# # Strassen weight sums moved to a separate buffer for part of the units, with the low/high split steps of the first-layer FFN reordered on the Vector and Scalar engines

A Trainium2 kernel in raw Bass, reviewed for correctness before it was run.

## The reference

~~~python
import jax, jax.numpy as jnp
from jax import lax
import numpy as np
D_MODEL = 1024
BATCH = 1
SEQ = 512
DEPTH = 2
DEC_BATCH = 8
DEC_SEQ = 16
PAST_LEN = 256
CHUNK = 64
N_EVEN = (DEPTH + 1) // 2
N_ODD = DEPTH // 2
POOL_WINDOWS = (2, 4, 8, 16)
N_POOL_GROUPS = len(POOL_WINDOWS)
D_POOL = D_MODEL // 2
POOL_GROUP = D_POOL // N_POOL_GROUPS
POOL_HIST = max(POOL_WINDOWS) - 1
SG_CHUNK = 128
D_SG = D_MODEL // 2
SG_HEADS = 4
SG_HEAD = D_SG // SG_HEADS
D_IN_EVEN = D_POOL + 2 * D_SG
GLA_HEADS = 4
GLA_DK = D_MODEL // 2 // GLA_HEADS
GLA_DV = D_MODEL // GLA_HEADS
GLA_GATE_RANK = 16
GLA_TAU = 16.0
D_QK = GLA_HEADS * GLA_DK
D_V = GLA_HEADS * GLA_DV
D_IN_ODD = 2 * D_QK + 2 * D_V + GLA_GATE_RANK
D_FF = -(-8 * D_MODEL // (3 * 256)) * 256
EPS = 1e-6
kernel_name = "streaming_pool_sgmlp_gla_hybrid_step"
def rms_norm(x, g):
    xf = x.astype(jnp.float32)
    y = xf * lax.rsqrt(jnp.mean(xf * xf, axis=-1, keepdims=True) + EPS)
    return (y * g.astype(jnp.float32)).astype(x.dtype)
def layer_norm(x, g, b):
    xf = x.astype(jnp.float32)
    mu = jnp.mean(xf, axis=-1, keepdims=True)
    var = jnp.mean(jnp.square(xf - mu), axis=-1, keepdims=True)
    y = (xf - mu) * lax.rsqrt(var + EPS) * g.astype(jnp.float32) + b.astype(jnp.float32)
    return y.astype(x.dtype)
def pool_mixer(a, hist, start, w_pool, pool_scale):
    B, L, _ = a.shape
    full = jnp.concatenate([hist.astype(a.dtype), a], axis=1)
    cs = jnp.cumsum(full.astype(jnp.float32), axis=1)
    cs = jnp.concatenate([jnp.zeros_like(cs[:, :1]), cs], axis=1)
    pos = start + jnp.arange(L)
    hi = cs[:, POOL_HIST + 1:]
    outs = []
    for gi, w in enumerate(POOL_WINDOWS):
        sl = slice(gi * POOL_GROUP, (gi + 1) * POOL_GROUP)
        lo = cs[:, POOL_HIST + 1 - w:POOL_HIST + 1 - w + L, sl]
        cnt = jnp.minimum(w, pos + 1).astype(jnp.float32)
        outs.append((hi[..., sl] - lo) / cnt[None, :, None])
    pooled = jnp.concatenate(outs, axis=-1) - a.astype(jnp.float32)
    pooled = pooled.reshape(B, L, N_POOL_GROUPS, POOL_GROUP)
    y = jnp.einsum('blgc,gcd->blgd', pooled, w_pool.astype(jnp.float32)).reshape(B, L, D_POOL)
    y = y * pool_scale.astype(jnp.float32)
    return y.astype(a.dtype), full[:, -POOL_HIST:]
def spatial_gate(u, v, w_s, b_s):
    B, L, _ = u.shape
    n = max(L // SG_CHUNK, 1)
    c = L // n
    mask = jnp.tril(jnp.ones((c, c), dtype=bool))
    w = jnp.where(mask[None], w_s[:, :c, :c], 0.0)
    vh = v.reshape(B, n, c, SG_HEADS, SG_HEAD)
    mixed = jnp.einsum('hts,bnshd->bnthd', w, vh)
    mixed = mixed + jnp.transpose(b_s[:, :c])[None, None, :, :, None]
    return u * mixed.reshape(B, L, D_SG)
def even_mixer(h, hist, start, w_in, w_pool, pool_scale, ln_v_g, ln_v_b, w_s, b_s, w_out):
    z = h @ w_in
    a = z[..., :D_POOL]
    u = jax.nn.gelu(z[..., D_POOL:D_POOL + D_SG])
    v = layer_norm(jax.nn.gelu(z[..., D_POOL + D_SG:]), ln_v_g, ln_v_b)
    ya, new_hist = pool_mixer(a, hist, start, w_pool, pool_scale)
    yb = spatial_gate(u, v, w_s, b_s)
    y = jnp.concatenate([ya, yb], axis=-1) @ w_out
    return y, new_hist, v
def gla_chunked(q, k, v, log_a, s0):
    B, L, H, _ = q.shape
    c = min(CHUNK, L)
    n = L // c
    def to_blocks(t):
        return t.astype(jnp.float32).reshape(B, n, c, H, -1).transpose(1, 0, 3, 2, 4)
    qc, kc, vc, gc = to_blocks(q), to_blocks(k), to_blocks(v), to_blocks(log_a)
    cum = jnp.cumsum(gc, axis=3)
    mask = jnp.tril(jnp.ones((c, c), dtype=bool))
    def step(s, inp):
        qi, ki, vi, bi = inp
        b_last = bi[:, :, -1:, :]
        q_dec = qi * jnp.exp(bi)
        k_inv = ki * jnp.exp(-bi)
        k_to_end = ki * jnp.exp(b_last - bi)
        att = jnp.where(mask, jnp.einsum('bhik,bhjk->bhij', q_dec, k_inv), 0.0)
        o = jnp.einsum('bhik,bhkv->bhiv', q_dec, s) + jnp.einsum('bhij,bhjv->bhiv', att, vi)
        s_new = jnp.exp(b_last[:, :, 0, :])[..., None] * s + jnp.einsum('bhjk,bhjv->bhkv', k_to_end, vi)
        return s_new, o
    s_fin, o = lax.scan(step, s0.astype(jnp.float32), (qc, kc, vc, cum))
    o = o.transpose(1, 0, 3, 2, 4).reshape(B, L, H, GLA_DV)
    return o.astype(q.dtype), s_fin.astype(s0.dtype)
def gla_mixer(h, s0, w_in, w_gate2, b_gate, g_onorm, w_out):
    B, L, _ = h.shape
    z = h @ w_in
    q = z[..., :D_QK].reshape(B, L, GLA_HEADS, GLA_DK) * (GLA_DK ** -0.5)
    k = z[..., D_QK:2 * D_QK].reshape(B, L, GLA_HEADS, GLA_DK)
    v = z[..., 2 * D_QK:2 * D_QK + D_V].reshape(B, L, GLA_HEADS, GLA_DV)
    r = z[..., 2 * D_QK + D_V:2 * D_QK + 2 * D_V]
    g_lr = z[..., 2 * D_QK + 2 * D_V:]
    log_a = jax.nn.log_sigmoid((g_lr @ w_gate2 + b_gate).astype(jnp.float32)) / GLA_TAU
    o, s_new = gla_chunked(q, k, v, log_a.reshape(B, L, GLA_HEADS, GLA_DK), s0)
    o = rms_norm(o, g_onorm.reshape(GLA_HEADS, GLA_DV)).reshape(B, L, D_V)
    y = (o * jax.nn.silu(r)) @ w_out
    return y, s_new
def swiglu(h, w_gate, w_up, w_down):
    return (jax.nn.silu(h @ w_gate) * (h @ w_up)) @ w_down
def trunk(x, start, pool_hist, gla_state, pre_mix_g, post_mix_g, pre_ffn_g, post_ffn_g,
          w_in_even, w_pool, pool_scale, ln_v_g, ln_v_b, w_s, b_s, w_out_even,
          w_in_odd, w_gate2, b_gate, g_onorm, w_out_odd, w_ffn_gate, w_ffn_up, w_ffn_down):
    new_pool, new_v, new_gla = [], [], []
    for l in range(DEPTH):
        h = rms_norm(x, pre_mix_g[l])
        if l % 2 == 0:
            e = l // 2
            y, hist, v = even_mixer(h, pool_hist[e], start, w_in_even[e], w_pool[e], pool_scale[e],
                                    ln_v_g[e], ln_v_b[e], w_s[e], b_s[e], w_out_even[e])
            new_pool.append(hist)
            new_v.append(v)
        else:
            o = l // 2
            y, s = gla_mixer(h, gla_state[o], w_in_odd[o], w_gate2[o], b_gate[o], g_onorm[o], w_out_odd[o])
            new_gla.append(s)
        x = x + rms_norm(y, post_mix_g[l])
        h = rms_norm(x, pre_ffn_g[l])
        x = x + rms_norm(swiglu(h, w_ffn_gate[l], w_ffn_up[l], w_ffn_down[l]), post_ffn_g[l])
    return x, jnp.stack(new_pool), jnp.stack(new_v), jnp.stack(new_gla)
def setup_inputs(seed: int = 0) -> dict:
    key = jax.random.key(seed)
    ks = jax.random.split(key, 32)
    nrm = lambda k, shape, s: jax.random.normal(k, shape, jnp.float32) * s
    gain = lambda k, shape: 1.0 + 0.05 * jax.random.normal(k, shape, jnp.float32)
    return {
        'x_prompt': nrm(ks[0], (BATCH, SEQ, D_MODEL), 1.0),
        'x_sample': nrm(ks[1], (DEC_BATCH, DEC_SEQ, D_MODEL), 1.0),
        'state_pool': nrm(ks[2], (N_EVEN, DEC_BATCH, POOL_HIST, D_POOL), 1.0),
        'state_gla': nrm(ks[3], (N_ODD, DEC_BATCH, GLA_HEADS, GLA_DK, GLA_DV), 1.0),
        'pre_mix_g': gain(ks[4], (DEPTH, D_MODEL)),
        'post_mix_g': gain(ks[5], (DEPTH, D_MODEL)),
        'pre_ffn_g': gain(ks[6], (DEPTH, D_MODEL)),
        'post_ffn_g': gain(ks[7], (DEPTH, D_MODEL)),
        'w_in_even': nrm(ks[8], (N_EVEN, D_MODEL, D_IN_EVEN), D_MODEL ** -0.5),
        'w_pool': nrm(ks[9], (N_EVEN, N_POOL_GROUPS, POOL_GROUP, POOL_GROUP), POOL_GROUP ** -0.5),
        'pool_scale': 1.0 + 0.1 * jax.random.normal(ks[10], (N_EVEN, D_POOL), jnp.float32),
        'ln_v_g': gain(ks[11], (N_EVEN, D_SG)),
        'ln_v_b': nrm(ks[12], (N_EVEN, D_SG), 0.02),
        'w_s': nrm(ks[13], (N_EVEN, SG_HEADS, SG_CHUNK, SG_CHUNK), SG_CHUNK ** -0.5),
        'b_s': 1.0 + 0.1 * jax.random.normal(ks[14], (N_EVEN, SG_HEADS, SG_CHUNK), jnp.float32),
        'w_out_even': nrm(ks[15], (N_EVEN, D_POOL + D_SG, D_MODEL), (D_POOL + D_SG) ** -0.5),
        'w_in_odd': nrm(ks[16], (N_ODD, D_MODEL, D_IN_ODD), D_MODEL ** -0.5),
        'w_gate2': nrm(ks[17], (N_ODD, GLA_GATE_RANK, D_QK), GLA_GATE_RANK ** -0.5),
        'b_gate': 1.0 + 0.1 * jax.random.normal(ks[18], (N_ODD, D_QK), jnp.float32),
        'g_onorm': gain(ks[19], (N_ODD, D_V)),
        'w_out_odd': nrm(ks[20], (N_ODD, D_V, D_MODEL), D_V ** -0.5),
        'w_ffn_gate': nrm(ks[21], (DEPTH, D_MODEL, D_FF), D_MODEL ** -0.5),
        'w_ffn_up': nrm(ks[22], (DEPTH, D_MODEL, D_FF), D_MODEL ** -0.5),
        'w_ffn_down': nrm(ks[23], (DEPTH, D_FF, D_MODEL), D_FF ** -0.5),
    }
def reference(x_prompt, x_sample, state_pool, state_gla, pre_mix_g, post_mix_g, pre_ffn_g, post_ffn_g,
              w_in_even, w_pool, pool_scale, ln_v_g, ln_v_b, w_s, b_s, w_out_even,
              w_in_odd, w_gate2, b_gate, g_onorm, w_out_odd, w_ffn_gate, w_ffn_up, w_ffn_down):
    weights = (pre_mix_g, post_mix_g, pre_ffn_g, post_ffn_g,
               w_in_even, w_pool, pool_scale, ln_v_g, ln_v_b, w_s, b_s, w_out_even,
               w_in_odd, w_gate2, b_gate, g_onorm, w_out_odd, w_ffn_gate, w_ffn_up, w_ffn_down)
    pool0 = jnp.zeros((N_EVEN, x_prompt.shape[0], POOL_HIST, D_POOL), x_prompt.dtype)
    gla0 = jnp.zeros((N_ODD, x_prompt.shape[0], GLA_HEADS, GLA_DK, GLA_DV), x_prompt.dtype)
    y_prompt, pool_prompt, _, gla_prompt = trunk(x_prompt, 0, pool0, gla0, *weights)
    y_sample, pool_sample, sg_v_sample, gla_sample = trunk(x_sample, PAST_LEN, state_pool, state_gla, *weights)
    return (y_prompt, y_sample, pool_prompt, pool_sample, sg_v_sample, gla_prompt, gla_sample)
_drawn_inputs = setup_inputs
def setup_inputs(seed=0):
    import zlib
    import numpy as np
    out = dict(_drawn_inputs(seed))
    spreads = {}
    factors = {'ln_v_b': 2.879}
    for name, (base, spread) in spreads.items():
        noise = np.random.default_rng([zlib.crc32(name.encode()), seed]).standard_normal(out[name].shape)
        drawn = base * np.exp(spread * noise) if base else spread * noise
        out[name] = __import__('jax').numpy.asarray(drawn.astype(out[name].dtype))
    for name, factor in factors.items():
        out[name] = (out[name] * factor).astype(out[name].dtype)
    return out
~~~

## The kernel before

This version passed the check below.

Parts that the change does not touch are left out, as marked.

~~~python
from contextlib import ExitStack
import concourse.bass as bass
import numpy as np
from concourse import mybir
F32 = mybir.dt.float32
F32R = mybir.dt.float32r
U32 = mybir.dt.uint32
ACT = mybir.ActivationFunctionType
ALU = mybir.AluOpType
P = 128
D = 1024
KB = D // P
PROMPT, STREAMS, STEP = 512, 8, 16
T = PROMPT + STREAMS * STEP
TT = T // P
HALF = T // 2
EPS = 1e-6
WINDOWS = (2, 4, 8, 16)
HIST = 15
SG = 512
HEADS, DK, DV = 4, 128, 256
TAU = 16.0
CHUNK = 64
D_FF = 2816
UW = 2 * P
PAIRS = D_FF // UW
PLAIN = 2
PARTS = ((0, 1), (2, 3), (4, 5), (6, 7), (8,), (9, 10))
CONSTS = 4 * P + 66
PRE_MIX, POST_MIX, PRE_FFN, POST_FFN, POOL_SCALE, O_NORM, B_GATE, ROWS = 0, 16, 32, 48, 64, 68, 76, 80
BEFORE = ((0, 1), (2, 3), (4, 5), (6, 7), (8, 9), (10,))
SLOT = (0, 1, 0, 1, 0, 1, 0, 1, 0, 1, 0)
BY_SEVEN = (1, 2, 3)
SPLIT_PAIRS = [p for n in BY_SEVEN for p in PARTS[n]]
def first_layer():
    yield from (("gate", 0), ("up", 0), ("gate", 1), ("up", 1), ("plain", 0), ("gate", 2))
    for n in BY_SEVEN:
        a, b = PARTS[n]
        yield from (("up", a), ("gate", b), ("up", b), ("gate", b + 1), ("down", n, 0), ("down", n, 1))
    yield from (("up", 8), ("gate", 9), ("up", 9), ("plain", 4), ("gate", 10), ("up", 10), ("plain", 5))
def second_layer():
    for n, pairs in enumerate(BEFORE):
        for p in pairs:
            yield from (("gate", p), ("up", p))
        yield "plain", n
FF_UNIT, FF_GROUP = ({}, {}), ({}, {})
# ... lines 47 to 52 left out
FF_UNITS = 3 * PAIRS
U_V, U_AU, U_OUT0, U_FF0 = 0, 2, 6, 10
U_QK = U_FF0 + FF_UNITS
U_G = U_QK + 1
U_VV = U_QK + 5
U_R = U_VV + 4
U_OUT1 = U_R + 4
U_FF1 = U_OUT1 + 4
UNITS = U_FF1 + FF_UNITS
_USES = [1] * UNITS
for _n, _part in enumerate(PARTS):
    for _i in range(len(_part)):
        if _n not in BY_SEVEN:
            _USES[U_FF0 + FF_UNIT[0]["plain", _n] + _i] = 4 // len(_part)
        _USES[U_FF1 + FF_UNIT[1]["plain", _n] + _i] = (1 - _i if _n == len(PARTS) - 1 else 2 // len(_part))
def used(u, j=None):
    return sum(_USES[:u]) + (_USES[u] if j is None else j + 1)
FF_GROUPS = FF_GROUP[0]["plain", 5] + 4
G_AU, G_OUT0, G_FF0 = 0, 4, 8
G_QK = G_FF0 + FF_GROUPS
G_G = G_QK + 1
G_OUT1 = G_QK + 5
G_FF1 = G_OUT1 + 4
def unit_of(layer, *step):
    return (U_FF0, U_FF1)[layer] + FF_UNIT[layer][step]
def group_of(layer, *step):
    return (G_FF0, G_FF1)[layer] + FF_GROUP[layer][step]
def product_index(layer, what, p):
# ... lines 81 to 83 left out
SEVENS = {}
# ... lines 85 to 88 left out
CORE = (("ends", 0), ("r", 0), ("ends", 1), ("ends", 2), ("ends", 3), ("r", 1), ("scores", 4),
# ... lines 90 to 98 left out
PIECES_R = 16
def is_norm(what, n):
    return what == "norm" or (what == "kv" and n[1] == 1)
_NORMS = [(what, n[0]) for what, *n in CORE if is_norm(what, n)]
SO_NORMED = [_NORMS.index(("kv", h)) + 1 for h in range(HEADS)]
O_NORMED = [_NORMS.index(("norm", t)) + 1 for t in range(PROMPT // P)]
TURNS = [tuple(n) for what, *n in CORE if what == "turn"]
def before(step, kind):
    return sum(what == kind for what, *_ in CORE[:CORE.index(step)])
def encoder(nc, a):
    with ExitStack() as ctx:
# ... lines 110 to 133 left out
        stage = at("stage", o_stage, [2, KB * UW])
        wh = at("wh", o_wh, [2, KB, UW], F32R)
        wl = at("wl", o_wl, [2, KB, UW], F32R)
        rs = at("rs", o_rs, [T])
        sq = at("sq", o_sq, [2, T])
        acc = at("acc", o_acc, [2, T])
        gate = at("gate", o_gate, [2, T])
        up = at("up", o_up, [2, T])
        diag = at("diag", o_diag, [TT, P])
        wsum = at("wsum", o_wl, [2, KB * UW])
        wsh, wsl = wh[:].rearrange("p s k c -> p s (k c)"), wl[:].rearrange("p s k c -> p s (k c)")
        wbh = at("wbh", o_hl, [5, 4 * P], F32R)
        wbl = at("wbl", o_hl + K10, [5, 4 * P], F32R)
        xq = at("xq", o_x, [KB, T], F32R)
        QUARTER = 4 * HALF
        hid_b = [(at("hb0h", o_hh, [3, HALF], F32R), [at("hb0l", o_hh + 3 * QUARTER, [3, HALF], F32R)]),
                 (at("hb1h", o_sq + 8 * QUARTER, [3, HALF], F32R),
                  [at("hb1l", o_hh + 14 * QUARTER, [2, HALF], F32R), at("hb1l_end", o_sq + 11 * QUARTER, [1, HALF], F32R)])]
        hid_t = [(at("ht0h", o_hh + 6 * QUARTER, [4, HALF], F32R), at("ht0l", o_hh + 10 * QUARTER, [4, HALF], F32R)),
# ... lines 153 to 160 left out
        HG = 64
        GROUPS = HALF // HG
# ... lines 163 to 179 left out
        AW = 16 + PROMPT + STREAMS * 32
# ... lines 181 to 211 left out
        S = [at("S0", o_gate, [HEADS, DV]), at("S1", o_gate + 4096, [HEADS, DV]), at("S2", o_x + 16384, [HEADS, DV])]
# ... lines 213 to 217 left out
        ps = ctx.enter_context(nc.psum_tensor("ps", [P, 8, 512], F32))
        flat = ps[:].rearrange("p b n -> p (b n)")
        def sem(name):
            return ctx.enter_context(nc.semaphore(name))
# ... lines 222 to 274 left out
        SMALL_LOADS = 6
        MIXER_STORES = 2
        U_QKS = (U_QK, U_QK + 2, U_QK + 3, U_QK + 4)
        GATE_BANKS = (4, 6, 0, 2)
        G_QKS = (G_QK, G_QK + 2, G_QK + 3, G_QK + 4)
        KT_BANK = (4, 2, 6, 4)
        SO_BANK = (3, 4)
        SCORES_BANK, TURN_BANK, O_BANK, KV_BANK = 2, 3, 4, 6
# ... lines 283 to 285 left out
        YA = ((2, 6), (3, 4), (0, 0), (1, 2))
# ... lines 287 to 306 left out
        BOUNDS = (
# ... lines 308 to 315 left out
        def blocks_of(u, m):
            return stage[:, u % 2, :].rearrange("p (k c) -> p k c", c=UW)[:, :, m * P:(m + 1) * P]
        def wait_ahead(engine, B, own, whole):
            if B["n"] == 1:
                engine.wait_ge(whole, B["u"] + 2)
            else:
                engine.wait_ge(own, B["n"] // 2 + 1)
        def f32(t):
            return t.bitcast(F32)
# ... lines 325 to 352 left out
                st = stage[:, u % 2, :].rearrange("p (k two c) -> p two k c", two=2, c=SG)
                return st[:, 0, :, 0:UW], st[:, 1, :, 0:UW], st[:, 0, :, UW:], st[:, 1, :, UW:]
            st = stage[:, u % 2, :].rearrange("p (k c) -> p k c", c=UW)
            return st[:, 0:4, 0:P], st[:, 4:8, 0:P], st[:, 0:4, P:], st[:, 4:8, P:]
        def raw_blocks(u):
            a11, a12, _, a22 = blocks(u)
            return a11, a12, a22
        def of_blocks(t, u):
            return t.rearrange("p (k c) -> p k c", c=cols_of(u))
        def ring(u, j):
            return (3 * SEVENS[u][0] + j) % 5
        def views(u, nk=KB, width=UW, first=0, n=UW):
            return tuple(w[:, u % 2, 0:nk * width].rearrange("p (k c) -> p k c", c=width)[:, :, first:first + n] for w in (wsh, wsl))
        def sums(u, i):
            return tuple(w[:, u % 2, 4 * P * i:4 * P * (i + 1)] for w in (wsh, wsl))
        def alone(u, j):
            return tuple(w[:, ring(u, j), :] for w in (wbh, wbl))
        def wait_products(engine, u, n):
            _, layer, what, *place = SEVENS[u]
# ... lines 372 to 375 left out
        def acc_bank(g, i):
            return ps[:, 4 * (g % 2) + i, 0:HALF]
        def quarter(t, m, h):
            return t[:, m, h * HALF:(h + 1) * HALF]
        def first_quarters(t):
# ... lines 381 to 393 left out
        LAST_SLAB = 2 * (len(PARTS) - 1)
        RIGHT, LEFT = slice(2 * UW, D), slice(UW, 2 * UW)
# ... lines 396 to 410 left out
        PIECES = 2 * KB
        LAG = 2
        ADDED_BY_DVE = (0, 6)
# ... lines 414 to 421 left out
        def _(sp):
            def load(u, src):
                sp.wait_ge(w_lo, u - 1)
                src = src.rearrange("(k p) c -> p k c", p=P)
                nk, width = src.shape[1:]
                dst = stage[:, u % 2, 0:nk * width].rearrange("p (k c) -> p k c", c=width)
                sp.dma_start(dst, src).then_inc(w_loaded[u % 2], 16)
            def load_ffn(layer):
# ... lines 430 to 443 left out
                sp.wait_ge(x_spilled, 16 * (2 * layer + 1))
                sp.wait_ge(w_used, used(last_gate_up(layer)))
                sp.dma_start(x[:].rearrange("p k n -> p (k n)"), a["x_spill"]).then_inc(x_back, 16)
            for j in range(KB + 1):
# ... lines 448 to 1062 left out
        def _(dve):
# ... lines 1064 to 1094 left out
            def x_lo(B, i):
                dve.wait_ge(xh_done, B["x"] + i + 1)
                dve.scalar_tensor_tensor(half(xl, i), half(x, i), gain(B["gq"] + i % KB), f32(half(xh, i)), ALU.mult, ALU.subtract).then_inc(xl_done, 1)
            def y_out(end, g, m, add):
                dve.wait_ge(w_used, end)
                if add:
                    dve.tensor_tensor(two(y, m), two(y, m), banks4(g), ALU.add).then_inc(acc_empty, 1)
# ... lines 1102 to 1114 left out
            def lo_ahead(B):
                dst, src = ahead_of(B, wl)
                wait_ahead(dve, B, ahead_hi, w_hi)
                dve.tensor_tensor(dst, src, f32(ahead_of(B, wh)[0]), ALU.subtract).then_inc(w_lo if B["n"] == 1 else ahead_lo, 1)
            def y_units(B, add, ends, ahead):
                g, n = B["g"] - 4, B["n"]
# ... lines 1121 to 1143 left out
            def boundary(B, u, add):
                n = B["n"]
                for i in range(PIECES):
# ... lines 1147 to 1163 left out
                    elif i == 3:
                        dve.wait_ge(w_used, used(u - 1))
                        y_piece(B, add, 1, 1, 1).then_inc(acc_empty, 1)
                    elif i == 4:
# ... lines 1168 to 1184 left out
                else:
                    dve.wait_ge(w_hi, u + 2)
                    dve.tensor_tensor(wl[:, (u + 1) % 2, :, P:], blocks_of(u + 1, 1), f32(wh[:, (u + 1) % 2, :, P:]), ALU.subtract).then_inc(w_lo, 1)
                norm_ms(pre_norm(n), ps[:, norm_banks(B["g"])[3], 0:TT], ms[:, 0:TT])
                norm_diag(pre_norm(n), rpre, ident, diag[:])
                if n == 1:
                    dve.wait_ge(rs_done, 2 + n)
            def raw_lo(u, blocks_=range(3)):
                for j in blocks_:
                    dve.wait_ge(raw_hi, 3 * SEVENS[u][0] + j + 1)
                    vh, vl = alone(u, j)
                    dve.tensor_tensor(of_blocks(vl, u), raw_blocks(u)[j], f32(of_blocks(vh, u)), ALU.subtract)
            def sums_lo(u, first=0, end=4):
                if first < 2:
                    dve.wait_ge(sums_hi, SEVENS[u][0] + 1)
                    dve.wait_ge(s_sums, 4 * SEVENS[u][0] + 3)
                if end > 2:
                    dve.wait_ge(w_hi, u + 1)
                cols = slice(4 * P * first, 4 * P * end)
                ins = dve.tensor_tensor(wsl[:, u % 2, cols], wsum[:, u % 2, cols], f32(wsh[:, u % 2, cols]), ALU.subtract)
                if end == 4:
                    ins.then_inc(w_lo, 1)
            def frames_lo(layer, i, b, src):
                dve.wait_ge(b_hi, 7 * layer + i)
                if i == 6:
                    dve.wait_ge(b_ready, 7 * layer + 5)
                dve.tensor_tensor(b[1], src, f32(b[0]), ALU.subtract).then_inc(b_ready, 1)
            def frames_sum(layer, i):
                b11, b12, b21, b22 = x[:, 0:4, HALF:], x[:, 0:4, 0:HALF], x[:, 4:8, HALF:], x[:, 4:8, 0:HALF]
                out, first, second = ((b11, b12, b11), (b12, b22, b12), (b22, b22, b11), (b21, b21, b22))[i]
                if i >= 2:
                    dve.wait_ge(t_sums, 4 * layer + 2 * i - 3)
                dve.tensor_tensor(out, first, second, ALU.subtract).then_inc(t_sums, 1)
            def x_normed(layer):
                dve.wait_ge(x_spilled, 16 * (2 * layer + 1))
# ... lines 1220 to 1222 left out
            def hid_low(layer, p):
                i = SLOT[p]
                dve.wait_ge(hid_hi, plain_hid(layer, p))
                dve.tensor_tensor(hl[:, 2 * i:2 * i + 2, :], up[:], f32(hh[:, 2 * i:2 * i + 2, :]), ALU.subtract).then_inc(hid_lo, 1)
            def plain_pair(layer, p):
                u, g = unit_of(layer, "gate", p), group_of(layer, "gate", p)
# ... lines 1229 to 1242 left out
                dve.wait_ge(acc_empty, g + 2)
                dve.tensor_tensor(up[:], up[:], gate[:], ALU.mult).then_inc(hid_done, 1)
                if p < PLAIN - 1:
                    lo(u + 3)
# ... lines 1247 to 1249 left out
                else:
                    lo(u + 3)
            def quarters(t, g, n):
                dve.wait_ge(prod_full, 6 * n + 4)
                dve.wait_ge(prod_out, 4 * n + 4)
                dve.tensor_tensor(quarter(t, 0, 0), quarter(t, 0, 0), acc_bank(g, 1), ALU.add)
                dve.tensor_tensor(quarter(t, 1, 0), quarter(t, 1, 0), quarter(t, 1, 1), ALU.add)
                dve.wait_ge(prod_full, 6 * n + 6)
                dve.tensor_tensor(quarter(t, 0, 1), quarter(t, 0, 1), acc_bank(g, 2), ALU.add).then_inc(c_done, 1)
            def gate_out(layer, p):
                u, g, n = unit_of(layer, "gate", p), group_of(layer, "gate", p), product_index(layer, "gate", p)
                raw_lo(u + 1)
                sums_lo(u + 1)
                quarters(gate, g, n)
                dve.wait_ge(w_used, used(u))
                dve.wait_ge(c_done, n + 1)
                dve.tensor_copy(quarter(gate, 1, 1), acc_bank(g, 0)).then_inc(acc_empty, 1)
            def up_out(layer, p):
                u, g, n = unit_of(layer, "up", p), group_of(layer, "up", p), product_index(layer, "up", p)
                if u + 1 in SEVENS:
                    raw_lo(u + 1)
                    sums_lo(u + 1)
# ... lines 1272 to 1276 left out
                dve.tensor_tensor(first_quarters(up), first_quarters(up), first_quarters(gate), ALU.mult)
                dve.wait_ge(w_used, used(u))
                dve.tensor_tensor(quarter(up, 1, 1), acc_bank(g, 0), quarter(gate, 1, 1), ALU.mult).then_inc(acc_empty, 1)
            def hid_split(p):
                q = SPLIT_PAIRS.index(p)
                i = q % 2
                b12, b11, b22, b21 = (quarter(up, m, h) for m in range(2) for h in range(2))
                t1, t3, t2, t4 = (hid_t_sum[i][:, j, :] for j in range(4))
                dve.wait_ge(acc_empty, group_of(0, "up", p) + 1)
                dve.tensor_tensor(t1, b12, b11, ALU.subtract).then_inc(hid_sums, 1)
                dve.tensor_tensor(t3, b22, b12, ALU.subtract).then_inc(hid_sums, 1)
                dve.wait_ge(hid_sums, 4 * q + 1)
                dve.tensor_tensor(t2, b22, t1, ALU.subtract).then_inc(hid_sums, 1)
                dve.wait_ge(hid_sums, 4 * q + 3)
                dve.tensor_tensor(t4, b21, t2, ALU.subtract).then_inc(hid_sums, 1)
                high, low = hid_b[i]
                flat_up = up[:].rearrange("p m (h n) -> p (m h) n", h=2)
                dve.wait_ge(hid_b_hi, q + 1)
                j = 0
                for l in low:
                    n = l.shape[1]
                    last = dve.tensor_tensor(l[:], flat_up[:, 1 + j:1 + j + n, :], f32(high[:, j:j + n, :]), ALU.subtract)
                    j += n
                last.then_inc(hid_b_lo, 1)
                high, low = hid_t[i]
                dve.wait_ge(hid_t_hi, q + 1)
                dve.tensor_tensor(low[:], hid_t_sum[i][:], f32(high[:]), ALU.subtract).then_inc(hid_t_lo, 1)
            def down_out_(n, i):
                u, g, d = unit_of(0, "down", n, i), group_of(0, "down", n, i), down_index(n, i)
                def add(product, m, h, bank, own=0):
                    if product < 7:
                        dve.wait_ge(down_full, 6 * d + product)
                    else:
                        dve.wait_ge(w_used, used(u))
                    if own:
                        dve.wait_ge(down_out, 5 * d + own)
                    dst = y_quarter(i, m, h)
                    return dve.tensor_tensor(dst, dst, down_bank(g, bank), ALU.add)
                raw_lo(u + 1, (0,))
                add(1, 0, 1, 0).then_inc(down_out, 1)
                raw_lo(u + 1, (1,))
                add(2, 1, 0, 1).then_inc(down_out, 1)
                raw_lo(u + 1, (2,))
                add(3, 0, 0, 0).then_inc(down_out, 1)
                sums_lo(u + 1, 0, 1)
                add(4, 0, 0, 1, own=3).then_inc(down_out, 1)
                sums_lo(u + 1, 1, 2)
                add(5, 1, 0, 0, own=2).then_inc(down_out, 1)
                sums_lo(u + 1, 2, 3)
                add(6, 0, 1, 1, own=1)
                sums_lo(u + 1, 3, 4)
                add(7, 1, 1, 0).then_inc(acc_empty, 1)
            def pairs_of(layer, n):
                for p in BEFORE[n]:
                    if p < PLAIN:
                        plain_pair(layer, p)
                    else:
                        gate_out(layer, p)
                        up_out(layer, p)
                        hid_low(layer, p)
            def ffn(B):
# ... lines 1338 to 1352 left out
                y_out(ends[2], g + 2, 4, False)
                sums_lo(u)
                frames_lo(0, 7, T4, x[:, 4:8, HALF:])
                y_out(ends[3], g + 3, 6, False)
                gate_out(0, 2)
                for n in BY_SEVEN:
                    first, second = PARTS[n]
                    up_out(0, first)
                    hid_split(first)
                    gate_out(0, second)
                    up_out(0, second)
                    hid_split(second)
                    gate_out(0, second + 1)
                    down_out_(n, 0)
                    down_out_(n, 1)
                up_out(0, 8)
                hid_low(0, 8)
                gate_out(0, 9)
                up_out(0, 9)
                hid_low(0, 9)
                u, g = down_units(0, 4)[0], group_of(0, "plain", 4)
                ends = [used(u, j) for j in range(4)]
# ... lines 1375 to 1386 left out
            def y_tile(t, cols, add, bank):
                dst = yF[:, t, cols]
                src = ps[:, bank, 0:cols.stop - cols.start]
                ins = dve.tensor_tensor(dst, dst, src, ALU.add) if add else dve.tensor_copy(dst, src)
                ins.then_inc(y_tile_out, 1)
            def even_tiles(end, cols, add):
                dve.wait_ge(w_used, end)
                for t in range(TT):
                    y_tile(t, cols, add, tile_bank(0, t))
            def odd_tiles(end, n, cols, add, tiles=range(TT)):
                for t in tiles:
                    if t < TT - 1:
                        dve.wait_ge(y_tile_full, 4 * n + t + 1)
                    else:
                        dve.wait_ge(w_used, end)
                    y_tile(t, cols, add, tile_bank(1, t))
            def last_ffn():
# ... lines 1404 to 1468 left out
            def x0_low(j):
                dve.wait_ge(x0_hi, j + 1)
                dve.scalar_tensor_tensor(x0_piece(xl, j), x0_piece(x, j), gain(PRE_MIX + X0[j][0]), f32(x0_piece(xh, j)), ALU.mult, ALU.subtract).then_inc(x0_lo, 1)
            def v0_low(j):
                v0_ready(dve, j, v_hi, w_hi)
                dve.tensor_tensor(v0_columns(wsl, j), v0_columns(stage, j), f32(v0_columns(wsh, j)), ALU.subtract).then_inc(w_lo if j in (2, 4) else v_lo, 1)
            def x0_add(i):
                dve.wait_ge(x0_squares, 2 * i + 4)
# ... lines 1477 to 1651 left out
            def gated_lo(k):
                dve.wait_ge(xh_done, X_OUT1 + k + 1)
                dve.tensor_tensor(ol[:, k, :], rg[:, k, :], f32(oh[:, k, :]), ALU.subtract).then_inc(xl_done, 1)
            for what, *n in CORE:
                if what == "ends":
# ... lines 1657 to 1703 left out
                elif what == "r":
                    i, = n
                    k, h = divmod(i, 2)
                    if i % 4 == 3:
                        dve.wait_ge(w_used, used(U_R + i // 4))
                    else:
                        dve.wait_ge(r_full_piece, 3 * (i // 4) + i % 4 + 1)
# ... lines 1711 to 1728 left out
        def _(act):
            def hi_wait(u):
                act.wait_ge(w_loaded[u % 2], 16 * loads(u))
                if u >= 2:
                    act.wait_ge(w_used, used(u - 2))
            def hi(u):
                hi_wait(u)
                act.activation(wsh[:, u % 2, :], flat_stage(u), ACT.Copy).then_inc(w_hi, 1)
            def hi_first(u):
                hi_wait(u)
                act.activation(wsh[:, u % 2, 0:2 * SG], flat_stage(u)[:, 0:2 * SG], ACT.Copy)
            def hi_second(u):
                act.activation(wsh[:, u % 2, 2 * SG:], flat_stage(u)[:, 2 * SG:], ACT.Copy).then_inc(w_hi, 1)
            def raw(u, *blocks_):
                for j in blocks_:
                    if j == 0:
                        hi_wait(u)
                    elif j == 2 and u - 1 in SEVENS:
                        wait_products(act, u - 1, 1)
                    act.activation(of_blocks(alone(u, j)[0], u), raw_blocks(u)[j], ACT.Copy).then_inc(raw_hi, 1)
            def sums_first(u):
                act.wait_ge(s_sums, 4 * SEVENS[u][0] + 2)
                act.activation(wsh[:, u % 2, 0:2 * SG], wsum[:, u % 2, 0:2 * SG], ACT.Copy).then_inc(sums_hi, 1)
            def sums_second(u):
                act.wait_ge(s_sums, 4 * SEVENS[u][0] + 4)
                act.activation(wsh[:, u % 2, 2 * SG:], wsum[:, u % 2, 2 * SG:], ACT.Copy).then_inc(w_hi, 1)
            def y_units(B, ahead):
                n, g = B["n"], B["g"] - 4
                for m in range(2):
                    if ahead[m]:
                        hi(ahead[m])
                    act.wait_ge(acc_empty, g + m + 1)
                    act.activation((acc, sq)[m][:], y[:, 2 * m:2 * m + 2, :], ACT.Square).then_inc(squares, 1)
                if n == 1:
                    hi(ahead[2])
# ... lines 1764 to 1772 left out
            def hi_ahead(B):
                dst, src = ahead_of(B, wh)
                act.wait_ge(w_loaded[(B["u"] + 1) % 2], 16 * loads(B["u"] + 1))
                act.wait_ge(y_blocks_full, 6 * B["n"] + 6)
                act.activation(dst, src, ACT.Copy).then_inc(w_hi if B["n"] == 1 else ahead_hi, 1)
            def rs_copy(n, b):
                act.wait_ge(r_full, n + 1)
                act.activation(halved(rs[:]), ps[:, b:b + 2, 0:HALF], ACT.Copy).then_inc(rs_done, 1)
            def boundary(B, u):
                n, squared = B["n"], 0
                for i in range(PIECES):
                    wait_x_added(act, n, i)
                    act.activation(half(xh, i), half(x, i), ACT.Copy, scale=gain(B["gq"] + i % KB)).then_inc(xh_done, 1)
                    if i == 0:
                        act.wait_ge(acc_empty, B["g"] - 1)
# ... lines 1788 to 1800 left out
                if n == 1:
                    act.wait_ge(w_used, used(u))
                    act.activation(two(qk, 0), banks4(G_QK), ACT.Copy).then_inc(acc_empty, 1)
                    hi(u + 2)
                else:
                    act.activation(wh[:, (u + 1) % 2, :, P:], blocks_of(u + 1, 1), ACT.Copy).then_inc(w_hi, 1)
                    act.wait_ge(w_used, used(u))
                    if n == 2:
                        act.wait_ge(prompt_out, 16)
                    act.activation(two(gate, 0), banks4(B["g"]), ACT.Copy).then_inc(acc_empty, 1)
                    hi(u + 2)
                rs_copy(pre_norm(n), norm_banks(B["g"])[2] if n == 1 else first_banks(B))
            def product_out(dst, g, i, n, full):
                act.wait_ge(prod_full, 6 * n + full)
                act.activation(dst, acc_bank(g, i), ACT.Copy).then_inc(prod_out, 1)
            def seven(t, g, n, u, after=None):
                more = u in SEVENS
                product_out(quarter(t, 0, 1), g, 0, n, 1)
                if after is not None:
                    hid_t_high(after)
                elif more:
                    raw(u, 0, 1)
                else:
                    hi_first(u)
                product_out(quarter(t, 1, 0), g, 1, n, 2)
                if after is not None:
                    raw(u, 0, 1)
                elif more:
                    raw(u, 2)
                else:
                    hi_second(u)
                product_out(quarter(t, 0, 0), g, 0, n, 3)
                if after is not None:
                    raw(u, 2)
                if more:
                    sums_first(u)
                    sums_second(u)
                product_out(quarter(t, 1, 1), g, 0, n, 5)
            def hid_b_high(p):
                q = SPLIT_PAIRS.index(p)
                act.wait_ge(acc_empty, group_of(0, "up", p) + 1)
                act.activation(hid_b[q % 2][0][:], up[:].rearrange("p m (h n) -> p (m h) n", h=2)[:, 1:4, :], ACT.Copy).then_inc(hid_b_hi, 1)
            def hid_t_high(p):
                q = SPLIT_PAIRS.index(p)
                act.wait_ge(hid_sums, 4 * (q + 1))
                act.activation(hid_t[q % 2][0][:], hid_t_sum[q % 2][:], ACT.Copy).then_inc(hid_t_hi, 1)
            def hid_high(layer, p):
                i = SLOT[p]
                act.activation(hh[:, 2 * i:2 * i + 2, :], up[:], ACT.Copy).then_inc(hid_hi, 1)
            def frames_hi(b, src):
                act.activation(b[0], src, ACT.Copy).then_inc(b_hi, 1)
            def plain_pair(layer, p):
                u, g = unit_of(layer, "gate", p), group_of(layer, "gate", p)
# ... lines 1854 to 1861 left out
                else:
                    act.wait_ge(xn_done, layer + 1)
                    frames_hi(B11, x[:, 0:4, HALF:])
                act.wait_ge(hid_done, PLAIN * layer + p + 1)
                hid_high(layer, p)
                if p == PLAIN - 1:
                    hi(u + 3)
            def gate_products(layer, p, after=None):
                u, g, n = unit_of(layer, "gate", p), group_of(layer, "gate", p), product_index(layer, "gate", p)
                seven(gate, g, n, u + 1, after)
                act.wait_ge(acc_empty, g + 1)
                act.activation(gate[:], gate[:], ACT.Silu).then_inc(silu_done, 1)
            def up_products(layer, p):
                u, g, n = unit_of(layer, "up", p), group_of(layer, "up", p), product_index(layer, "up", p)
                if layer == 0 and p - 1 in SPLIT_PAIRS:
                    act.wait_ge(hid_b_lo, SPLIT_PAIRS.index(p - 1) + 1)
                else:
                    act.wait_ge(hid_lo, plain_hid(layer, p - 1))
                seven(up, g, n, u + 1)
                if layer == 0 and p in SPLIT_PAIRS:
# ... lines 1882 to 1885 left out
            def frames(layer):
                act.wait_ge(w_used, used(unit_of(layer, "up", PLAIN - 1)))
                act.wait_ge(t_sums, 4 * layer + 1)
                frames_hi(T1, x[:, 0:4, HALF:])
# ... lines 1890 to 1900 left out
            def ffn(B):
# ... lines 1902 to 1909 left out
                gate_products(0, 2)
                for n in BY_SEVEN:
                    first, second = PARTS[n]
                    up_products(0, first)
                    gate_products(0, second, after=first)
                    up_products(0, second)
                    gate_products(0, second + 1, after=second)
                    for i in range(2):
                        u = unit_of(0, "down", n, i) + 1
                        raw(u, 0, 1, 2)
                        sums_first(u)
                        sums_second(u)
                up_products(0, 8)
                gate_products(0, 9)
                up_products(0, 9)
                u = unit_of(0, "gate", 10)
                raw(u, 0, 1, 2)
                sums_first(u)
                sums_second(u)
# ... lines 1929 to 1952 left out
            def first_columns(t):
                act.wait_ge(tile_rstd, t + 1)
                act.wait_ge(y_gained, t + 1)
                act.activation(yF[:, t, 0:UW], yg[:, t, 0:UW], ACT.Copy, scale=rstd[:, t:t + 1]).then_inc(first_scaled, 1)
            def last_ffn():
                parts(1)
# ... lines 1959 to 1966 left out
                def x_copy(t):
                    act.wait_ge(xF_full, t + 1)
                    act.activation(xF[:, t, :], span(tile_bank(1, 0), D), ACT.Copy).then_inc(xF_done, 1)
                def square_right(t):
                    square(t, RIGHT, y_tiles_out(t, 1), TT + t)
# ... lines 1972 to 1988 left out
                act.wait_ge(out_ready, TT + 1)
                act.dma_start(a["y_sample"].rearrange("b s d -> (b s) d")[:, SG:], yF[:, 4, SG:]).then_inc(stores, 16)
            act.dma_start(gains[:], a["rows"]).then_inc(gains_load, 16)
            for j, (k, end) in enumerate(V0):
                act.dma_start(v0_columns(stage, j).rearrange("p (k c) -> p k c", c=SG),
                              a["w_in_even"][0, k * P:end * P, 4 * UW:].rearrange("(k p) c -> p k c", p=P)).then_inc(v_load[j], 16)
            def x0_high(j):
                act.wait_ge(x_load[j], 16)
                act.activation(x0_piece(xh, j), x0_piece(x, j), ACT.Copy, scale=gain(PRE_MIX + X0[j][0])).then_inc(x0_hi, 1)
            def v0_high(j):
                act.wait_ge(v_load[j], 16)
                act.activation(v0_columns(wsh, j), v0_columns(stage, j), ACT.Copy).then_inc(w_hi if j in (2, 4) else v_hi, 1)
            def x0_square(k):
                act.activation(y[:, k, :], x[:, k, :], ACT.Square).then_inc(x0_squares, 1)
# ... lines 2003 to 2027 left out
            for t in range(TT):
                if t < 4:
                    act.wait_ge(v_full, t + 1)
                else:
                    act.wait_ge(w_used, used(U_V + 1))
                act.activation(gv[:, t, :], ps[:, t, :], ACT.Gelu_apprx_tanh, scale=rpre[:, t:t + 1]).then_inc(v_gelu, 1)
                if t == 3:
# ... lines 2035 to 2110 left out
            for what, *n in CORE:
                if what == "ends":
                    h, = n
                    act.wait_ge(kt_full, h + 1)
                    act.activation(kend[:, 0:4, tile(h)], span(KT_BANK[h])[:, 0:PROMPT].rearrange("p (t n) -> p t n", n=P), ACT.Copy).then_inc(kt_done, 1)
                    if h == 3:
                        hi(U_R + 1)
# ... lines 2118 to 2127 left out
                elif what == "turn":
                    t, i = n
                    act.wait_ge(o_turned, TURNS.index((t, i)) + 1)
                    act.activation(qk[:, 4 * i:4 * i + 4, tile(t)], ps[:, turn_bank(t, i), :].rearrange("p (k n) -> p k n", n=P), ACT.Copy).then_inc(o_back, 1)
                elif what == "gate":
                    k, = n
                    act.wait_ge(gated, k + 1)
                    act.activation(oh[:, k, :], rg[:, k, :], ACT.Copy).then_inc(xh_done, 1)
                elif what in ("out", "o"):
                    if what == "out":
# ... lines 2138 to 2153 left out
        def _(pool):
            steps = [0]
            def step(ins):
                steps[0] += 1
                ins.then_inc(pool_step, 1)
                pool.wait_ge(pool_step, steps[0])
            def norm(n, dst, src):
# ... lines 2161 to 2209 left out
                last.then_inc(windows_done, 1)
            def spill(B):
                n = B["n"]
                pool.wait_ge(x_added_dve, len(ADDED_BY_DVE) * (n + 1))
                pool.wait_ge(x_added_pool, (PIECES - len(ADDED_BY_DVE)) * (n + 1))
                pool.dma_start(a["x_spill"], x[:].rearrange("p k n -> p (k n)")).then_inc(x_spilled, 16)
            def weight_sums(u):
                s = SEVENS[u][0]
                a11, a12, a21, a22 = blocks(u)
                s3, s1, s2, s4 = (of_blocks(wsum[:, u % 2, 4 * P * i:4 * P * (i + 1)], u) for i in range(4))
                pool.wait_ge(w_loaded[u % 2], 16 * loads(u))
                if u - 2 in SEVENS:
                    wait_products(pool, u - 2, 5)
                else:
                    pool.wait_ge(w_used, used(u - 2))
                pool.tensor_tensor(s3, a11, a21, ALU.subtract).then_inc(s_sums, 1)
                pool.tensor_tensor(s1, a21, a22, ALU.add).then_inc(s_sums, 1)
                pool.wait_ge(s_sums, 4 * s + 1)
                pool.tensor_tensor(s2, a22, s3, ALU.subtract).then_inc(s_sums, 1)
                pool.wait_ge(s_sums, 4 * s + 3)
                pool.tensor_tensor(s4, a12, s2, ALU.subtract).then_inc(s_sums, 1)
            def ffn(B, layer):
                boundary(B)
                spill(B)
                for u in SEVENS:
                    if SEVENS[u][1] == layer:
                        weight_sums(u)
                pool.wait_ge(w_used, used(last_gate_up(layer)))
            ffn(BOUNDS[0], 0)
            pool.memset(w2[:], 0.0).then_inc(w2_zeroed, 1)
# ... lines 2240 to 2308 left out
_OUTS = {
# ... lines 2310 to 2325 left out
def kernel(**inputs):
# ... lines 2327 to 2338 left out
    aps = {name: nc.dram_tensor(name, x.shape, mybir.dt.from_np(x.dtype), kind="ExternalInput").ap() for name, x in arrays.items()}
    for name, shape in _OUTS.items():
        aps[name] = nc.dram_tensor(name, shape, F32, kind="ExternalOutput").ap()
    aps["x_spill"] = nc.dram_tensor("x_spill", (P, KB * T), F32, kind="Internal").ap()
# ... lines 2343 to 2350 left out
~~~

## The change

The change lets GpSimd form the four Strassen weight sums of a unit before TensorE has finished with the unit two back. For the units that allow it, the sums go to a scratch area at `o_sq` instead of on top of `wsl`. Around the split hidden blocks, the Scalar and Vector work is reordered so that raw blocks, hidden sums, products and the Silu are served nearer to when TensorE needs them. The arithmetic stays the same; only placement and order change.

~~~diff
--- before.py
+++ after.py
@@ -31,8 +31,9 @@
 BEFORE = ((0, 1), (2, 3), (4, 5), (6, 7), (8, 9), (10,))
 SLOT = (0, 1, 0, 1, 0, 1, 0, 1, 0, 1, 0)
 BY_SEVEN = (1, 2, 3)
 SPLIT_PAIRS = [p for n in BY_SEVEN for p in PARTS[n]]
+SPLIT_DOWN = [("down", n, i) for n in BY_SEVEN for i in range(2)]
 def first_layer():
     yield from (("gate", 0), ("up", 0), ("gate", 1), ("up", 1), ("plain", 0), ("gate", 2))
     for n in BY_SEVEN:
         a, b = PARTS[n]
@@ -139,9 +140,10 @@
         acc = at("acc", o_acc, [2, T])
         gate = at("gate", o_gate, [2, T])
         up = at("up", o_up, [2, T])
         diag = at("diag", o_diag, [TT, P])
-        wsum = at("wsum", o_wl, [2, KB * UW])
+        wsum_apart = at("wsum_apart", o_sq, [4 * SG])
+        wsum_in_place = at("wsum_in_place", o_wl, [2, KB * UW])
         wsh, wsl = wh[:].rearrange("p s k c -> p s (k c)"), wl[:].rearrange("p s k c -> p s (k c)")
         wbh = at("wbh", o_hl, [5, 4 * P], F32R)
         wbl = at("wbl", o_hl + K10, [5, 4 * P], F32R)
         xq = at("xq", o_x, [KB, T], F32R)
@@ -358,8 +360,14 @@
             a11, a12, _, a22 = blocks(u)
             return a11, a12, a22
         def of_blocks(t, u):
             return t.rearrange("p (k c) -> p k c", c=cols_of(u))
+        def sums_apart(u):
+            _, layer, _, p = SEVENS[u][0:4]
+            return layer == 1 or p <= PARTS[BY_SEVEN[0]][1] and u <= unit_of(0, "up", 3) or u >= unit_of(0, "gate", 9)
+        def wsum(u, first=0, end=4):
+            t = wsum_apart[:] if sums_apart(u) else wsum_in_place[:, u % 2, :]
+            return t[:, SG * first:SG * end]
         def ring(u, j):
             return (3 * SEVENS[u][0] + j) % 5
         def views(u, nk=KB, width=UW, first=0, n=UW):
             return tuple(w[:, u % 2, 0:nk * width].rearrange("p (k c) -> p k c", c=width)[:, :, first:first + n] for w in (wsh, wsl))
@@ -1196,13 +1204,14 @@
                     dve.tensor_tensor(of_blocks(vl, u), raw_blocks(u)[j], f32(of_blocks(vh, u)), ALU.subtract)
             def sums_lo(u, first=0, end=4):
                 if first < 2:
                     dve.wait_ge(sums_hi, SEVENS[u][0] + 1)
-                    dve.wait_ge(s_sums, 4 * SEVENS[u][0] + 3)
+                    if not sums_apart(u):
+                        dve.wait_ge(s_sums, 4 * SEVENS[u][0] + 3)
                 if end > 2:
                     dve.wait_ge(w_hi, u + 1)
                 cols = slice(4 * P * first, 4 * P * end)
-                ins = dve.tensor_tensor(wsl[:, u % 2, cols], wsum[:, u % 2, cols], f32(wsh[:, u % 2, cols]), ALU.subtract)
+                ins = dve.tensor_tensor(wsl[:, u % 2, cols], wsum(u, first, end), f32(wsh[:, u % 2, cols]), ALU.subtract)
                 if end == 4:
                     ins.then_inc(w_lo, 1)
             def frames_lo(layer, i, b, src):
                 dve.wait_ge(b_hi, 7 * layer + i)
@@ -1255,12 +1264,17 @@
                 dve.tensor_tensor(quarter(t, 0, 0), quarter(t, 0, 0), acc_bank(g, 1), ALU.add)
                 dve.tensor_tensor(quarter(t, 1, 0), quarter(t, 1, 0), quarter(t, 1, 1), ALU.add)
                 dve.wait_ge(prod_full, 6 * n + 6)
                 dve.tensor_tensor(quarter(t, 0, 1), quarter(t, 0, 1), acc_bank(g, 2), ALU.add).then_inc(c_done, 1)
-            def gate_out(layer, p):
+            def gate_out(layer, p, split=False):
                 u, g, n = unit_of(layer, "gate", p), group_of(layer, "gate", p), product_index(layer, "gate", p)
-                raw_lo(u + 1)
-                sums_lo(u + 1)
+                if split:
+                    raw_lo(u + 1, (2,))
+                    sums_lo(u + 1, 0, 2)
+                    sums_lo(u + 1, 2, 4)
+                else:
+                    raw_lo(u + 1)
+                    sums_lo(u + 1)
                 quarters(gate, g, n)
                 dve.wait_ge(w_used, used(u))
                 dve.wait_ge(c_done, n + 1)
                 dve.tensor_copy(quarter(gate, 1, 1), acc_bank(g, 0)).then_inc(acc_empty, 1)
@@ -1298,8 +1312,9 @@
                     last = dve.tensor_tensor(l[:], flat_up[:, 1 + j:1 + j + n, :], f32(high[:, j:j + n, :]), ALU.subtract)
                     j += n
                 last.then_inc(hid_b_lo, 1)
                 high, low = hid_t[i]
+                raw_lo(unit_of(0, "gate", p + 1) + 1, (0, 1))
                 dve.wait_ge(hid_t_hi, q + 1)
                 dve.tensor_tensor(low[:], hid_t_sum[i][:], f32(high[:]), ALU.subtract).then_inc(hid_t_lo, 1)
             def down_out_(n, i):
                 u, g, d = unit_of(0, "down", n, i), group_of(0, "down", n, i), down_index(n, i)
@@ -1311,21 +1326,19 @@
                     if own:
                         dve.wait_ge(down_out, 5 * d + own)
                     dst = y_quarter(i, m, h)
                     return dve.tensor_tensor(dst, dst, down_bank(g, bank), ALU.add)
+                add(1, 0, 1, 0).then_inc(down_out, 1)
                 raw_lo(u + 1, (0,))
-                add(1, 0, 1, 0).then_inc(down_out, 1)
+                add(2, 1, 0, 1).then_inc(down_out, 1)
                 raw_lo(u + 1, (1,))
-                add(2, 1, 0, 1).then_inc(down_out, 1)
+                add(3, 0, 0, 0).then_inc(down_out, 1)
                 raw_lo(u + 1, (2,))
-                add(3, 0, 0, 0).then_inc(down_out, 1)
+                add(4, 0, 0, 1, own=3).then_inc(down_out, 1)
                 sums_lo(u + 1, 0, 1)
-                add(4, 0, 0, 1, own=3).then_inc(down_out, 1)
-                sums_lo(u + 1, 1, 2)
                 add(5, 1, 0, 0, own=2).then_inc(down_out, 1)
-                sums_lo(u + 1, 2, 3)
+                sums_lo(u + 1, 1, 4)
                 add(6, 0, 1, 1, own=1)
-                sums_lo(u + 1, 3, 4)
                 add(7, 1, 1, 0).then_inc(acc_empty, 1)
             def pairs_of(layer, n):
                 for p in BEFORE[n]:
                     if p < PLAIN:
@@ -1358,12 +1371,12 @@
                 for n in BY_SEVEN:
                     first, second = PARTS[n]
                     up_out(0, first)
                     hid_split(first)
-                    gate_out(0, second)
+                    gate_out(0, second, split=True)
                     up_out(0, second)
                     hid_split(second)
-                    gate_out(0, second + 1)
+                    gate_out(0, second + 1, split=True)
                     down_out_(n, 0)
                     down_out_(n, 1)
                 up_out(0, 8)
                 hid_low(0, 8)
@@ -1747,12 +1760,12 @@
                         wait_products(act, u - 1, 1)
                     act.activation(of_blocks(alone(u, j)[0], u), raw_blocks(u)[j], ACT.Copy).then_inc(raw_hi, 1)
             def sums_first(u):
                 act.wait_ge(s_sums, 4 * SEVENS[u][0] + 2)
-                act.activation(wsh[:, u % 2, 0:2 * SG], wsum[:, u % 2, 0:2 * SG], ACT.Copy).then_inc(sums_hi, 1)
+                act.activation(wsh[:, u % 2, 0:2 * SG], wsum(u, 0, 2), ACT.Copy).then_inc(sums_hi, 1)
             def sums_second(u):
                 act.wait_ge(s_sums, 4 * SEVENS[u][0] + 4)
-                act.activation(wsh[:, u % 2, 2 * SG:], wsum[:, u % 2, 2 * SG:], ACT.Copy).then_inc(w_hi, 1)
+                act.activation(wsh[:, u % 2, 2 * SG:], wsum(u, 2, 4), ACT.Copy).then_inc(w_hi, 1)
             def y_units(B, ahead):
                 n, g = B["n"], B["g"] - 4
                 for m in range(2):
                     if ahead[m]:
@@ -1815,13 +1828,11 @@
                 act.activation(dst, acc_bank(g, i), ACT.Copy).then_inc(prod_out, 1)
             def seven(t, g, n, u, after=None):
                 more = u in SEVENS
                 product_out(quarter(t, 0, 1), g, 0, n, 1)
-                if after is not None:
-                    hid_t_high(after)
-                elif more:
+                if after is None and more:
                     raw(u, 0, 1)
-                else:
+                elif not more:
                     hi_first(u)
                 product_out(quarter(t, 1, 0), g, 1, n, 2)
                 if after is not None:
                     raw(u, 0, 1)
@@ -1830,13 +1841,18 @@
                 else:
                     hi_second(u)
                 product_out(quarter(t, 0, 0), g, 0, n, 3)
                 if after is not None:
+                    hid_t_high(after)
                     raw(u, 2)
                 if more:
                     sums_first(u)
+                if after is not None:
+                    product_out(quarter(t, 1, 1), g, 0, n, 5)
+                if more:
                     sums_second(u)
-                product_out(quarter(t, 1, 1), g, 0, n, 5)
+                if after is None:
+                    product_out(quarter(t, 1, 1), g, 0, n, 5)
             def hid_b_high(p):
                 q = SPLIT_PAIRS.index(p)
                 act.wait_ge(acc_empty, group_of(0, "up", p) + 1)
                 act.activation(hid_b[q % 2][0][:], up[:].rearrange("p m (h n) -> p (m h) n", h=2)[:, 1:4, :], ACT.Copy).then_inc(hid_b_hi, 1)
@@ -1868,9 +1884,12 @@
                     hi(u + 3)
             def gate_products(layer, p, after=None):
                 u, g, n = unit_of(layer, "gate", p), group_of(layer, "gate", p), product_index(layer, "gate", p)
                 seven(gate, g, n, u + 1, after)
-                act.wait_ge(acc_empty, g + 1)
+                if u + 1 in SEVENS and SEVENS[u + 1][2] != "down" or layer:
+                    silu(layer, p)
+            def silu(layer, p):
+                act.wait_ge(acc_empty, group_of(layer, "gate", p) + 1)
                 act.activation(gate[:], gate[:], ACT.Silu).then_inc(silu_done, 1)
             def up_products(layer, p):
                 u, g, n = unit_of(layer, "up", p), group_of(layer, "up", p), product_index(layer, "up", p)
                 if layer == 0 and p - 1 in SPLIT_PAIRS:
@@ -1915,9 +1934,12 @@
                     up_products(0, second)
                     gate_products(0, second + 1, after=second)
                     for i in range(2):
                         u = unit_of(0, "down", n, i) + 1
-                        raw(u, 0, 1, 2)
+                        raw(u, 0, 1)
+                        if i == 0:
+                            silu(0, second + 1)
+                        raw(u, 2)
                         sums_first(u)
                         sums_second(u)
                 up_products(0, 8)
                 gate_products(0, 9)
@@ -2215,14 +2237,19 @@
                 pool.dma_start(a["x_spill"], x[:].rearrange("p k n -> p (k n)")).then_inc(x_spilled, 16)
             def weight_sums(u):
                 s = SEVENS[u][0]
                 a11, a12, a21, a22 = blocks(u)
-                s3, s1, s2, s4 = (of_blocks(wsum[:, u % 2, 4 * P * i:4 * P * (i + 1)], u) for i in range(4))
+                s3, s1, s2, s4 = (of_blocks(wsum(u, i, i + 1), u) for i in range(4))
                 pool.wait_ge(w_loaded[u % 2], 16 * loads(u))
-                if u - 2 in SEVENS:
-                    wait_products(pool, u - 2, 5)
-                else:
-                    pool.wait_ge(w_used, used(u - 2))
+                if not sums_apart(u):
+                    if u - 2 in SEVENS:
+                        wait_products(pool, u - 2, 5)
+                    else:
+                        pool.wait_ge(w_used, used(u - 2))
+                elif u == unit_of(0, "gate", 9):
+                    pool.wait_ge(w_used, used(unit_of(0, *SPLIT_DOWN[-1])))
+                elif u > unit_of(SEVENS[u][1], "gate", PLAIN):
+                    pool.wait_ge(w_lo, max(v for v in SEVENS if v < u) + 1)
                 pool.tensor_tensor(s3, a11, a21, ALU.subtract).then_inc(s_sums, 1)
                 pool.tensor_tensor(s1, a21, a22, ALU.add).then_inc(s_sums, 1)
                 pool.wait_ge(s_sums, 4 * s + 1)
                 pool.tensor_tensor(s2, a22, s3, ALU.subtract).then_inc(s_sums, 1)
~~~

## The check

The check is the build for the chip, then a run in the instruction-level simulator with its race detector on. The run must end, and the outputs must be finite and agree with the reference within bounds. The ways it can end:

A. it passes
B. a data race: two accesses to the same memory (SBUF, PSUM or DRAM) that nothing orders, a PSUM bank conflict among them
C. a semaphore race: a wait that different increments can meet, or an increment or clear that is not ordered with a wait and can change what the wait sees
D. deadlock or hang: instructions wait on each other for ever, whether the build finds the cycle, the simulator stops, or the run times out
E. NaN or inf turns up in an output or on the way
F. wrong values: finite, but they differ from the reference by more than the check allows
G. a read of memory that was never written or still holds another tile's data, or an access out of bounds
H. the build refuses the kernel: no space, an operand or instruction that the hardware rules do not allow, or a check of the builder such as low-precision accumulation
I. the chip stops the program with an error

## The review, before the run

**The new buffer.** `wsum_apart` is 4·512 fp32 = 8192 bytes at `o_sq`. `hb1h` starts at `o_sq + 8 * QUARTER` = 10240, so it is not touched. The hidden-block layout leaves quarters 0 to 8 at `o_sq` for the second `hid_t` pair, used by odd positions of `SPLIT_PAIRS` (pairs 3, 5, 7). `sums_apart` selects gate 2 to up 3, gate 9 onward, and all of layer 1. Down 1 has `p` = 1, but `u <= unit_of(0, "up", 3)` excludes it.

**up 3 to hid_t[1].** `hid_split(3)` overwrites the area. Vector has already run `sums_lo` of up 3, which waited `w_hi`, and `hid_split` first waits for `acc_empty` of up 3, which Vector raises after it. Scalar incremented that after its own reads and after `s_sums` 4s+4. Ordered.

**hid_t[1] to gate 9.** GpSimd waits `used(unit_of(0, *SPLIT_DOWN[-1]))`, so TensorE has finished down (3,1), the last reader of pair 7. Ordered.

**Unit to unit.** GpSimd waits `w_lo >= v + 1` for the preceding seven-product unit `v`. `w_lo` comes from the closing `sums_lo`, after `sums_hi` and `w_hi`, so Vector and Scalar reads are both covered.

**First write per layer.** Gate 2 waits only for `w_loaded`. Its load needs `w_lo >= u - 1`, the low half of the first plain-0 unit. The high half of that unit needs TensorE to have finished gate 1, after the boundary's norm matmuls. The boundary's use of `sq` and `acc` is therefore over.

**Dropped guard on `wsl`.** Except at gate 9, GpSimd no longer waits for `u - 2` to be used on apart units. Scalar's `raw(u, 0)` still calls `hi_wait`, which waits `used(u - 2)`, and `sums_first` follows it. Vector writes `wsl` only after `sums_hi`, so both halves remain protected.

**Dropped `s_sums` wait in `sums_lo`.** It protected s3 from being overwritten in place before s2 read it. With a separate source nothing is overwritten. Reads of s2 and s4 still wait `w_hi`. In-place units keep the wait, including the (0,1), (1,4) and (0,2) splits; (2,4) waits `w_hi`.

**Deadlock around `hid_split`.** Vector now waits for `raw(u, 0, 1)` before `hid_t_hi`. Scalar order is product 1, product 2, raw 0 and 1, product 3, `hid_t_high`, raw 2. `hid_t_high` needs `hid_sums` 4(q+1), emitted before Vector's new wait. Products 1 to 3 of gate p+1 need its `w_lo`, given in `up_out(p)`, and nothing that Vector gives after `up_out(p)`. No cycle.

**Counts.** `raw_hi` still rises in order 0, 1, 2 per unit. `gate_out(split=True)` takes only block 2 because `hid_split` took 0 and 1. `prod_out` remains four per product set in order 1, 2, 3, 5.

**Deferred Silu.** It is skipped for gates 4, 6, 8, whose next unit is a down, and issued once each at `i == 0`. All other layer-0 gates that go through `gate_products` are followed by an up in `SEVENS`; layer 1 always issues it. Its `acc_empty` wait is met by `gate_out`, which does not need the following raw blocks. `silu_done` keeps its order, and `gate` is not refilled before it.

**`down_out_`.** The adds keep five `down_out` increments and the `own` waits 3, 2, 1. Product 7 needs add 5, which precedes `sums_lo(u + 1, 1, 4)`. That wait depends on Scalar and GpSimd, which need at most product 1 of the current down and product 5 or completion of the unit before it. No cycle.

**Shapes and numerics.** Slices are multiples of 512 on both sides. `SEVENS[u][0:4]` fits both tuple lengths. Values are unchanged fp32 sums; each slice is written before it is read.

**Least trusted.** The omitted buffer list: layer 1 now holds `o_sq` through up 10. A gain row or scratch tile placed there early for the last FFN would race. The visible last-FFN squares come after the sums in program order, and boundary 2 already rewrites `sq` and `acc`, which closes earlier users. A second doubt is an omitted `sums_first` placed before its `raw`; every visible one comes after.

A 0.76, B 0.11, C 0.02, D 0.06, E 0.01, F 0.02, G 0.01, H 0.01, I 0.00

Forecast: A

## The result

The version passed the check. It also gave the right result on a Trainium2 chip.

## Why

The version passed the simulator with the race detector on and gave the right result on the chip. No earlier try and no run with a part left out is shown. What follows is therefore read from the code; every "would have" is not run.

**The separate buffer against the hidden blocks.** `wsum_apart` at `o_sq` is 2048 fp32 values, 8192 bytes. `hb1h` starts at `o_sq + 8 * QUARTER`, 10240 bytes, so those two do not meet. The second `hid_t` pair is defined in lines left out. The gate-9 wait on `SPLIT_DOWN[-1]` suggests that it lies at `o_sq`. `sums_apart` keeps the two uses apart in time:
- The early window ends with `u <= unit_of(0, "up", 3)`. The sums of up 3 are fully read in `gate_out(0, second, split=True)` for gate 3, before `hid_split(3)`, which first waits for `acc_empty` of up 3, raised by a later Vector instruction in `up_out`.
- The late window opens with gate 9, where GpSimd runs `pool.wait_ge(w_used, used(unit_of(0, *SPLIT_DOWN[-1])))`, the end of down (3, 1).

Without the `u <=` clause all six down units would match. Their `SEVENS[u][3]` is 1, 2 or 3, and all three satisfy `p <= 3`. If the second `hid_t` pair lies at `o_sq`, their sums would then land on hidden blocks that are still in use.

**One buffer, no parity.** The old sums had a slot for each `u % 2`; the new buffer has one. The line `pool.wait_ge(w_lo, max(v for v in SEVENS if v < u) + 1)` orders its reuse. `w_lo` for unit v is raised by the closing `sums_lo`, which waited on `w_hi`, so both Scalar's reads and Vector's reads are over. A wait on `w_loaded` alone would have let s3 of the next unit overwrite sums not yet split.

**The dropped wait on unit u - 2.** GpSimd no longer writes into `wsl` for these units. Scalar's `raw(u, 0)` still calls `hi_wait(u)`, which waits for `used(u - 2)`, and `sums_first(u)` follows it in the shown callers. For these units Vector writes `wsl` only after `sums_hi`. So both halves of the slot remain protected through Scalar.

**The dropped `s_sums` wait in `sums_lo`.** It kept the in-place s3 from being overwritten before `s2` was formed from it. With a separate source there is nothing to overwrite. In-place units keep the wait because it stands under `if not sums_apart(u)`. Removing it for all units would have opened a race on s3.

**The new order around `hid_split`.** On Vector, `raw_lo(..., (0, 1))` now stands before the wait on `hid_t_hi`, and both stand before the next `gate_out`. On Scalar, `raw(u, 0, 1)` stands before `hid_t_high(after)`, and both stand before `silu`. `hid_t_high` needs only `hid_sums`, which Vector raises earlier in `hid_split`. Had `raw(u, 0, 1)` been put behind the Silu, Vector would wait in `hid_split` for `raw_hi`. Scalar would wait at the Silu for `acc_empty`, which Vector gives only later, in `gate_out`.

**The deferred Silu.** It is skipped in `gate_products` where the next unit is a down, that is for gates 4, 6 and 8. The down loop issues it once each at `i == 0`. Its `acc_empty` comes from `gate_out(0, second + 1, split=True)`, which stands before `down_out_` on Vector and needs none of the later raw blocks. Dropping the `i == 0` test would have given two Silus on one gate.

**Not settled.** TensorE's stream, the placement of the second `hid_t` pair and part of the last FFN's scratch are left out. That they fit rests on the pass, not on lines shown.

## On a chip

A simulator pass shows one set of engine timings, and the chip's can differ; here the stated result is that the chip also gave the right values. The Trainium skill's VectorE page says that on silicon a Vector instruction's read right after another Vector instruction's write can be stale without a semaphore. The shown dependent sums in `hid_split` carry such waits on `hid_sums`; those in `weight_sums`, on GpSimd, carry the like on `s_sums`.

## The review in hindsight

The forecast was right. The deciding steps were tying each dropped GpSimd wait to a wait that still holds on Scalar or Vector (`hi_wait` before `sums_first`, `sums_hi` before the `wsl` write) and tying single-buffer reuse to `w_lo >= v + 1`. The order check around `hid_split` then closed the hang.

Two steps were thinner than they read. "Down 1 has `p` = 1, but `u <= unit_of(0, "up", 3)` excludes it" names only one group. For a down unit that field is n, so downs 2 and 3 also pass `p <= 3`; the same clause removes all of them, and the conclusion stands. "Product 7 needs add 5" is stated as fact. It depends on TensorE's stream, which is not in the shown code; it is an inference, which the five `down_out` increments and the bank arguments of `add` support.

Putting the least trust in the unseen users of `o_sq` was sound, since that is the part the shown lines cannot close.

## What to carry to other kernels

When an intermediate moves out of a slot into a separate buffer, list what each removed wait protected and find the line that still protects it, for every engine that still writes the old slot. When the new buffer has fewer copies than the old one, check that the wait that allows its reuse cannot pass before every reader, on every engine, has finished. When steps are reordered on two engines, lay both orders side by side and check that the waits, followed through the other engines as well, form no cycle.
